# A change to a kernel

A Trainium2 kernel in raw Bass. Each change is traced through the code before it is run; then its result is given, and at the end why.

## The inputs

From the reference program:

~~~python
D_MODEL = 1024
BATCH = 1
SEQ = 256
DEPTH = 2
D_RNN = D_MODEL
N_LRU_BLOCKS = 8
LRU_BLOCK = D_RNN // N_LRU_BLOCKS
CONV_WIDTH = 4
CONV_PAD_LEFT = 1
LRU_C = 8.0
HEAD_DIM = 64
HEADS_PER_GROUP = 4
WINDOWS = (128, 512, 2048)
DILATIONS = (1, 4, 16)
N_GROUPS = len(WINDOWS)
N_ATT_HEADS = N_GROUPS * HEADS_PER_GROUP
ATT_WIDTH = N_ATT_HEADS * HEAD_DIM
ATT_OUT = HEADS_PER_GROUP * HEAD_DIM
ROT_DIM = HEAD_DIM // 4
ROPE_THETA = 500000.0
BAND_BLOCK = 64
N_BRANCHES = 2
IN_WIDTH = 2 * D_RNN + 3 * ATT_WIDTH + N_BRANCHES * D_MODEL
D_FF = 2816
N_EXPERTS = 8
TOP_K = 2
D_EXPERT = 3584
N_DENSE = (DEPTH + 1) // 2
N_MOE = DEPTH // 2
RMS_EPS = 1e-6
kernel_name = "hybrid_rglru_dilated_attn_moe_encoder"
_drawn_inputs = setup_inputs
def setup_inputs(seed: int = 0) -> dict:
    key = jax.random.key(seed)
    ks = jax.random.split(key, 24)
    f32 = jnp.float32
    def nrm(k, shape, fan_in):
        return jax.random.normal(k, shape, f32) * (fan_in ** -0.5)
    u = jax.random.uniform(ks[10], (DEPTH, 2, D_RNN), f32, 0.9, 0.999)
    a0 = u ** (1.0 / LRU_C)
    lru_lambda = jnp.log(a0) - jnp.log1p(-a0)
    return {
        "x": jax.random.normal(ks[0], (BATCH, SEQ, D_MODEL), f32),
        "norm_mix_g": 1.0 + 0.02 * jax.random.normal(ks[1], (DEPTH, D_MODEL), f32),
        "w_in": nrm(ks[2], (DEPTH, D_MODEL, IN_WIDTH), D_MODEL),
        "conv_w": nrm(ks[3], (DEPTH, CONV_WIDTH, D_RNN), CONV_WIDTH),
        "conv_b": 0.02 * jax.random.normal(ks[4], (DEPTH, D_RNN), f32),
        "w_rgate": nrm(ks[5], (DEPTH, 2, N_LRU_BLOCKS, LRU_BLOCK, LRU_BLOCK), LRU_BLOCK),
        "b_rgate": 0.02 * jax.random.normal(ks[6], (DEPTH, 2, D_RNN), f32),
        "w_igate": nrm(ks[7], (DEPTH, 2, N_LRU_BLOCKS, LRU_BLOCK, LRU_BLOCK), LRU_BLOCK),
        "b_igate": 0.02 * jax.random.normal(ks[8], (DEPTH, 2, D_RNN), f32),
        "lru_lambda": lru_lambda,
        "w_proj_lru": nrm(ks[11], (DEPTH, D_RNN, D_MODEL), D_RNN),
        "w_proj_att": nrm(ks[12], (DEPTH, ATT_OUT, D_MODEL), ATT_OUT),
        "w_out": nrm(ks[13], (DEPTH, D_MODEL, D_MODEL), D_MODEL),
        "norm_ffn_g": 1.0 + 0.02 * jax.random.normal(ks[14], (DEPTH, D_MODEL), f32),
        "w_dense_gate": nrm(ks[15], (N_DENSE, D_MODEL, D_FF), D_MODEL),
        "w_dense_up": nrm(ks[16], (N_DENSE, D_MODEL, D_FF), D_MODEL),
        "w_dense_down": nrm(ks[17], (N_DENSE, D_FF, D_MODEL), D_FF),
        "w_router": nrm(ks[18], (N_MOE, D_MODEL, N_EXPERTS), D_MODEL),
        "w_exp_gate": nrm(ks[19], (N_MOE, N_EXPERTS, D_MODEL, D_EXPERT), D_MODEL),
        "w_exp_up": nrm(ks[20], (N_MOE, N_EXPERTS, D_MODEL, D_EXPERT), D_MODEL),
        "w_exp_down": nrm(ks[21], (N_MOE, N_EXPERTS, D_EXPERT, D_MODEL), D_EXPERT),
        "final_norm_g": 1.0 + 0.02 * jax.random.normal(ks[22], (D_MODEL,), f32),
    }
def setup_inputs(seed=0):
    import zlib
    import numpy as np
    out = dict(_drawn_inputs(seed))
    spreads = {}
    factors = {'b_rgate': 3.326, 'b_igate': 2.945, 'final_norm_g': 2.824}
    for name, (base, spread) in spreads.items():
        noise = np.random.default_rng([zlib.crc32(name.encode()), seed]).standard_normal(out[name].shape)
        drawn = base * np.exp(spread * noise) if base else spread * noise
        out[name] = __import__('jax').numpy.asarray(drawn.astype(out[name].dtype))
    for name, factor in factors.items():
        out[name] = (out[name] * factor).astype(out[name].dtype)
    return out
~~~

## The kernel

This version passes the check below. Parts that the changes do not touch are left out, as marked.

~~~python
from contextlib import ExitStack
import numpy as np
import concourse.bass as bass
from concourse import mybir
F32 = mybir.dt.float32
F32R = mybir.dt.float32r
I32 = mybir.dt.int32
ALU = mybir.AluOpType
ACT = mybir.ActivationFunctionType
AX = mybir.AxisListType
P = 128
D = 1024
KT = D // P
T = 256
TB = T // P
DEPTH = 2
CB = 512
HEADS, SLOTS, GROUPS, DH = 12, 4, 3, 64
QK = 2 * HEADS * DH
VW = HEADS * DH
WINDOWS, DILATIONS = (128, 512, 2048), (1, 4, 16)
UNITS = TB * SLOTS
F_DENSE, F_EXP, EXPERTS = 2816, 3584, 8
EPS = 1e-6
SCALE = DH ** -0.5
NEG = -1e30
PART = 2048
HALF = PART // 2
R = 6
H = 4
LAG = 2
MIXER = ([(("x", n), "n", i) for i in range(2) for n in range(2)]
# ... lines 33 to 37 left out
DSTEPS = F_DENSE // CB
ESTEPS = F_EXP // CB
E_PARTS = 6 * ESTEPS
NPASS_TOKENS = P
def dense_order():
    out = []
    for c in range(DSTEPS + 1):
        kind, parts = ("n", 2) if c < DSTEPS else ("h", 1)
        step = [((w, c), kind, i) for w in ("gate", "up") for i in range(parts)]
        out += sorted(step, key=lambda part: part[2]) if c == 0 else step
        if c:
            out += [(("down", c - 1, n), "n", 0) for n in range(2)]
    return out[:-1] + [(("down", DSTEPS, 0), "s", 0)] + out[-1:]
def expert_order():
    out = []
    for c in range(ESTEPS):
        out += [("gate", c), ("up", c)]
        if 0 < c < ESTEPS - 2:
            out += [("down", c - 1)]
    return out + [("down", c) for c in range(ESTEPS - 3, ESTEPS)]
def schedule():
    steps = []
    def norm_half(k, n):
        steps.extend([("xg", k, n), ("sq", k, n)])
# ... lines 62 to 64 left out
    for L in range(DEPTH):
        side = {}
        def at(gap, *what):
            side.setdefault(gap, []).extend(what)
        if L == 0:
            for i in range(3):
                at(1.5 + i / 2, ("rate", i))
        at(3, ("evac", ("x", 0)))
        at(4, ("tx", 0), ("evac", ("x", 1)), ("conv", 0))
        at(5, ("tx", 1), ("lg", 0, 0), ("conv", 1))
        at(6, ("evac", ("qkv", 0)), ("conv", 2), ("lg", 0, 1))
        at(7, ("conv", 3), ("lg", 0, 2))
        at(8, ("evac", ("qkv", 1)), ("lg", 0, 3))
        for (d, hf), (tanh, decay, root, scan) in zip(
                ((0, 0), (0, 1), (1, 0), (1, 1)),
                ((8, 8.5, 9.5, 10), (10.5, 11, 12, 12.5), (13.5, 14, 15, 15.5), (16, 16.5, 17, 17.5))):
            at(tanh, ("la", d, hf))
            at(decay, ("le", d, hf))
            at(root, ("lb", d, hf))
            at(scan, ("ls", d, hf))
        at(10, ("evac", ("qkv", 2)), ("rope",))
        at(12, ("evac", ("qkv", 3)), ("lg", 1, 0))
        at(12.5, ("lg", 1, 1))
        at(13, ("evac", ("qkv", 4)), ("lg", 1, 2))
        at(14.5, ("lg", 1, 3))
        at(15, ("evac", ("y", 0)))
        at(15.5, ("ty", 0))
        at(17, ("evac", ("y", 1)))
        at(17.5, ("ty", 1))
        at(18, ("tq", 0), ("tq", 1))
        at(18.5, ("tq", 2), ("tq", 3))
        at(19, ("tq", 4), ("tq", 5), ("evac", ("g1", 0)))
        for i, gap in enumerate((19.5, 20, 20.5, 21.5, 22, 22.5, 23.5, 24, 24.5, 25.5)):
            stages = [("av", i - 2), ("ap", i - 1), ("as", i)]
            at(gap, *(s for s in stages if 0 <= s[1] < UNITS))
        at(21, ("evac", ("g1", 1)), ("lf", 0))
        at(22, ("lf", 1))
        at(23, ("evac", ("g0", 0)), ("lf", 2))
        at(24, ("lf", 3))
        at(25, ("evac", ("g0", 1)))
        at(26, ("ta",))
# ... lines 106 to 148 left out
STEPS = schedule()
def tables():
# ... lines 151 to 153 left out
    for L in range(DEPTH):
# ... lines 155 to 157 left out
    for j, (key, kind, i, width) in enumerate(todo):
# ... lines 159 to 161 left out
        if key not in kinds:
# ... lines 163 to 168 left out
                    p = ring[width] % width
                    ring[width] += 1
                pair[key].append(p)
                freed[key].append(uses[p])
                uses[p] += TB
    turn, n = {}, 0
    count = {"tn": 2, "tx": 2, "ty": 2, "tq": 1, "ap": 2, "av": 1, "ta": 1, "tm": 2, "th": 2}
    for s in STEPS:
        if s[0] in count:
            turn[s] = n
            n += count[s[0]]
    return half_at, last_half, pair, freed, kinds, turn, n, 2 * len(todo)
HALF_AT, LAST_HALF, PAIR, FREED, KIND, TURN, N_TURN, N_HALF = tables()
STATIC_PARTS = N_HALF // 2
TOTAL_PARTS = STATIC_PARTS + EXPERTS * E_PARTS
assert E_PARTS % R == 0 and (2 * E_PARTS) % H == 0
C_ID, C_IOTA, C_BEFORE, C_ONES = 0, P, 2 * P, 3 * P
C_MASK = 4 * P
C_COS = C_MASK + TB * GROUPS * T
C_SIN = C_COS + TB * 8
C_LOW = C_SIN + TB * 8
C_END = C_LOW + EXPERTS * EXPERTS
V_CONVW = 0
V_CONVB = V_CONVW + DEPTH * 4 * KT
V_BR = V_CONVB + DEPTH * KT
V_BI = V_BR + DEPTH * 2 * KT
V_LAM = V_BI + DEPTH * 2 * KT
V_ROUTER = V_LAM + DEPTH * 2 * KT
V_END = V_ROUTER + KT * EXPERTS
E_AT = {key: 4 * i for i, key in enumerate(expert_order())}
E_HALVES = 2 * E_PARTS
AT_COMBINE = [E_AT["up", 0] + 2 + 4 * i for i in range(4)]
AT_SLOT = E_AT["down", 0] + 6
AT_SELECT = AT_SLOT + 2
AT_HID = [E_AT["up", c + 1] for c in range(ESTEPS - 2)] + [E_AT["down", c] for c in
                                                          range(ESTEPS - 3, ESTEPS - 1)]
AT_GATHER = [E_AT["down", ESTEPS - 2] + 2 + j for j in range(2)]
E_USE = {what: n for n, (_, what) in enumerate(sorted(
    [(h, ("combine", i)) for i, h in enumerate(AT_COMBINE)] + [(AT_SLOT, ("slot", 0))]
    + [(h, ("hid", c)) for c, h in enumerate(AT_HID)] + [(h, ("gather", j)) for j, h in enumerate(AT_GATHER)]))}
E_TURNS = len(E_USE)
assert E_TURNS % 2 == 0
def build(nc, stream, gates_w, x_in, norms, consts_in, vecs_in, out):
    with ExitStack() as ctx:
        def keep(name, shape, dt=F32, into=ctx):
            return into.enter_context(nc.sbuf_tensor(name, shape, dt))
        def sem(name):
            return ctx.enter_context(nc.semaphore(name))
# ... lines 217 to 222 left out
        xn = keep("xn", [P, TB, D])
# ... lines 224 to 226 left out
        NC = DEPTH * 2 * KT
        rate = keep("rate", [P, 3, NC])
        small = keep("small", [P, 64])
        with ExitStack() as m:
            wg = keep("wg", [P, 2, 2, KT, P], into=m)
        with ExitStack() as m:
            sm = keep("sm", [P, 2, GROUPS * T], into=m)
            pt = keep("pt", [P, 2 * GROUPS, P], into=m)
            att = keep("att", [P, TB, T], into=m)
            att_hi = keep("att_hi", [P, 2, T], F32R, m)
            att_lo = keep("att_lo", [P, 2, T], F32R, m)
        keep("wg_place", [P, 4 * KT * P])
        arena = ExitStack()
        with arena:
            qk = keep("qk", [P, TB, QK], into=arena)
            v = keep("v", [P, TB, VW], into=arena)
# ... lines 243 to 283 left out
            share = keep("share", [P, TB, EXPERTS + 2], into=m)
            most = keep("most", [P, 2], into=m)
            most_i = keep("most_i", [P, 2], I32, m)
        bank = [ctx.enter_context(nc.psum_tensor(f"bank{i}", [P, CB], F32)) for i in range(4)]
        mid = ctx.enter_context(nc.psum_tensor("mid", [P, 2, CB], F32))
        turn = [ctx.enter_context(nc.psum_tensor(f"turn{i}", [P, CB], F32)) for i in range(2)]
        def acc(p, b):
            return mid[:, b, :] if p == 2 else bank[2 * p + b][:, :]
        ident = const[:, C_ID:C_ID + P]
        iota = const[:, C_IOTA:C_IOTA + P]
        before = const[:, C_BEFORE:C_BEFORE + P]
        ones = const[:, C_ONES:C_ONES + P]
        band = const[:, C_MASK:C_COS].rearrange("p (b k) -> p b k", b=TB)
# ... lines 297 to 305 left out
        ms, sd, rstd = (small[:, 2 * i:2 * i + 2] for i in range(3))
        mx, nm, rs, rr = (small[:, 8 + 2 * i:10 + 2 * i] for i in range(4))
# ... lines 308 to 319 left out
        turned = sem("turned")
        turn_hi = sem("turn_hi")
        turn_free = [sem(f"turn_free{i}") for i in range(2)]
# ... lines 323 to 340 left out
        gelu_ready = sem("gelu_ready")
        lru_full = sem("lru_full")
        lru_hi_ready = sem("lru_hi_ready")
        lru_ready = sem("lru_ready")
        nm_ready = sem("neg_max_ready")
        p_ready = sem("probs_ready")
        merged = sem("merged")
        silu_ready = sem("silu_ready")
        xn_hi_ready = sem("xn_hi_ready")
        xn_lo_ready = sem("xn_lo_ready")
        rw_ready = sem("router_weights_ready")
        logit_full = sem("logits_full")
        logit_rows = sem("logit_rows")
# ... lines 354 to 369 left out
        def product_done(eng, key):
            eng.wait_ge(used, LAST_HALF[key])
        def bank_full(eng, idx):
            eng.wait_ge(turned, idx + 1)
        def bank_read(eng, idx):
            eng.wait_ge(turn_free[idx % 2], idx // 2 + 1)
        def split_hi(act, h, e=0):
            part = h // 2
            if h % 2 == 0:
                act.wait_ge(landed[part % R], 16 * (part // R + 1) + e * (16 * E_PARTS // R))
            if h >= H:
                act.wait_ge(used, h - H + 1 + e * 2 * E_PARTS)
            lo = (h % 2) * HALF
            nc.scalar.activation(w_hi[:, h % H, :], raw[:, part % R, lo:lo + HALF],
                                 ACT.Copy).then_inc(hi_ready, 1)
        def split_lo(dve, h, e=0):
            part = h // 2
            lo = (h % 2) * HALF
            dve.wait_ge(hi_ready, h + 1 + e * 2 * E_PARTS)
            nc.vector.tensor_tensor(w_lo[:, h % H, :], raw[:, part % R, lo:lo + HALF],
                                    w_hi[:, h % H, :].bitcast(F32), ALU.subtract).then_inc(lo_ready, 1)
        def mm3(out_, s_hi, s_lo, wh, wl, start, stop):
            nc.tensor.matmul(out_, s_hi, wh, start=start, stop=False)
            nc.tensor.matmul(out_, s_hi, wl, start=False, stop=False)
            return nc.tensor.matmul(out_, s_lo, wh, start=False, stop=stop)
        def half_of(key, part):
            return HALF_AT[key, part]
        def scans_done(L, d, hf):
            return (L * 2 + d) * KT + 4 * (hf + 1)
        def evac_value(key, n=0):
            return FREED[key][n] + TB
        def evacuated(eng, key, n=0):
            eng.wait_ge(pair_free[PAIR[key][n]], evac_value(key, n))
        def mid_before(L, use):
            lru = min(use, 8)
            at_ = use - lru
            return L * 16 + use, L * (8 * 4 + 8) + 4 * lru + at_
        def xslice(n):
            return slice(n * CB, (n + 1) * CB)
        def x_done(eng, k, n, b):
            L = (k - 1) // 2
            if k == 0:
                eng.wait_ge(s_x[n], 16)
                return
            if k % 2:
                key = (L, ("out", n))
            else:
                key = (L, ("down", DSTEPS, 0) if n == 0 else ("down", DSTEPS - 1, 1))
            eng.wait_ge(pair_free[PAIR[key][0]], FREED[key][0] + b + 1)
# ... lines 419 to 422 left out
        def _(sp):
            def load(slot_, part, group):
                sp.dma_start(raw[:, slot_, :], stream[part, :, :]).then_inc(landed[slot_], 16)
            def load_x(n):
                sp.dma_start(x[:, :, xslice(n)], x_in.rearrange("(b p) d -> p b d", p=P)[:, :, xslice(n)]
                             ).then_inc(s_x[n], 16)
# ... lines 429 to 438 left out
            for part in range(TOTAL_PARTS // R * R, TOTAL_PARTS + 1):
                sp.wait_ge(lo_ready, 2 * (part - R + 1))
                load(part % R, part, 0)
            sp.wait_ge(route_ready, 1)
# ... lines 443 to 455 left out
        def _(pool):
            def load_gain(k):
                pool.dma_start(gain[:, :], norms[k:k + 1, :].to_broadcast([P, D])).then_inc(s_gain, 16)
# ... lines 459 to 461 left out
            for s in STEPS:
# ... lines 463 to 475 left out
                elif s[0] == "rope":
                    L = s[1]
# ... lines 478 to 482 left out
                    NH = QK // DH
# ... lines 484 to 487 left out
                    W = TB * NH * 8
# ... lines 489 to 497 left out
        def _(act):
# ... lines 499 to 501 left out
            def turn_high(dst, src, idx):
                bank_full(act, idx)
                nc.scalar.activation(dst, src, ACT.Copy).then_inc(turn_hi, 1)
                hi[0] += 1
            ahead = [0]
            def split_half():
                split_hi(act, ahead[0])
                ahead[0] += 1
            def square(k, n, b, place):
                if n == 0 and b == 0 and k:
                    act.wait_ge(ms_ready, k)
                nc.scalar.activation(place, x[:, b, xslice(n)], ACT.Square,
                                     accum_out=ss[:, n, b:b + 1]).then_inc(sq_sum, 1)
            def deviation(k):
                act.wait_ge(ms_ready, k + 1)
                nc.scalar.activation(sd, ms, ACT.Sqrt).then_inc(sd_ready, 1)
            for s in STEPS:
# ... lines 519 to 542 left out
                elif kind == "evac":
# ... lines 544 to 547 left out
                    if what in ("x", "y", "qkv"):
# ... lines 549 to 558 left out
                        nc.scalar.activation(dst, acc(p, 0)[:, 0:w], ACT.Copy,
                                             scale=rstd[:, 0:1]).then_inc(pair_free[p], 1)
                    elif what in ("g0", "g1"):
                        product_done(act, key)
# ... lines 563 to 567 left out
                        for b in range(TB):
                            dst = qk[:, b, xslice(n)] if what == "g1" else sg0[:, b, xslice(n)]
                            nc.scalar.activation(dst, acc(p, b), ACT.Sigmoid,
                                                 scale=rstd[:, b:b + 1]).then_inc(pair_free[p], 1)
                    elif what == "gate":
                        product_done(act, key)
# ... lines 574 to 581 left out
                elif kind == "ty":
                    _, L, c = s
                    for k in range(2):
# ... lines 585 to 587 left out
                        nc.scalar.activation(gy[:, n:n + 2, :],
                                             turn[idx % 2][:, :].rearrange("p (n t) -> p n t", n=2),
                                             ACT.Gelu_apprx_tanh).then_inc(turn_free[idx % 2], 1)
                elif kind == "lg":
                    _, L, d, pr = s
# ... lines 593 to 600 left out
                elif kind == "la":
# ... lines 602 to 605 left out
                    else:
                        act.wait_ge(scanned, 4 * k)
                    act.wait_ge(mid_free, mid_before(L, d * 4 + 2 * hf + 1)[1] + 4)
                    for q in range(4):
                        n = 4 * hf + q
# ... lines 611 to 624 left out
                elif kind == "lb":
                    nc.scalar.activation(root[:, :, :], root[:, :, :], ACT.Sqrt).then_inc(sq_ready, 1)
                elif kind == "lf":
                    _, L, pr = s
# ... lines 629 to 631 left out
                elif kind == "tq" and s[2] % 2 == 0:
                    idx = TURN[s]
                    bank_full(act, idx)
                    act.wait_ge(scanned, scans_done(s[1], 1, 1))
                    nc.scalar.activation(qkT[:, s[2], :, :],
                                         turn[idx % 2][:, :].rearrange("p (a t) -> p a t", a=2),
                                         ACT.Copy).then_inc(turn_free[idx % 2], 1)
                elif kind == "as":
                    _, L, u = s
                    k = 8 * L + u
                    act.wait_ge(nm_ready, k + 1)
                    nc.scalar.activation(sm[:, u % 2, :], sm[:, u % 2, :], ACT.Exp,
                                         bias=nm[:, u % 2:u % 2 + 1], scale=SCALE,
                                         accum_out=rs[:, u % 2:u % 2 + 1]).then_inc(p_ready, 1)
                elif kind == "ap":
                    idx = TURN[s]
                    bank_full(act, idx)
                    nc.scalar.activation(pt[:, 0:4, :],
                                         turn[idx % 2][:, :].rearrange("p (a t) -> p a t", a=4),
                                         ACT.Copy).then_inc(turn_free[idx % 2], 1)
                elif kind == "ta":
                    turn_high(att_hi[:, :, :],
                              turn[TURN[s] % 2][:, :].rearrange("p (a t) -> p a t", a=2), TURN[s])
                elif kind == "tm":
# ... lines 656 to 670 left out
            for b in range(TB):
                nc.scalar.activation(xn_hi[:, b, :], xn[:, b, :], ACT.Copy,
                                     scale=rstd[:, b:b + 1]).then_inc(xn_hi_ready, 1)
            act.wait_ge(top_ready, 1)
            nc.scalar.activation(lg[:, :, :], lg[:, :, :], ACT.Exp).then_inc(share_exp, 1)
            def experts(pas):
                t0 = T0 + pas * (2 + EXPERTS * E_TURNS + 4)
                h0 = H0 + pas * EXPERTS * E_HALVES
                def full(idx, e):
                    act.wait_ge(turned, idx + 1 + e * E_TURNS)
                def gather_hi(first, j, e):
                    full(first + j, e)
                    nc.scalar.activation(g_hi[:, 4 * j:4 * j + 4, :],
                                         turn[(first + j) % 2][:, :].rearrange("p (k t) -> p k t", k=4),
                                         ACT.Copy).then_inc(g_hi_ready, 1)
                def output_hi(n, e):
                    act.wait_ge(used, h0 + e * E_HALVES)
                    nc.scalar.activation(y_hi[:, xslice(n)], mid[:, n, :], ACT.Copy).then_inc(y_hi_ready, 1)
                for j in range(2):
                    gather_hi(t0, j, 0)
# ... lines 691 to 724 left out
        def _(pe):
            def turn_bank(idx):
                if idx >= 2:
                    pe.wait_ge(turn_free[idx % 2], idx // 2)
                return turn[idx % 2]
            def gemm(key, part, hh, s_hi, s_lo):
# ... lines 731 to 735 left out
                if part == 0 and hh == 0:
                    for n in range(width):
                        if FREED[key][n]:
                            pe.wait_ge(pair_free[PAIR[key][n]], FREED[key][n])
                    if key[1] == ("lru", 0):
                        pe.wait_ge(mid_free, mid_before(key[0], 8 + UNITS)[1])
                h = half_of(key, part) + hh
                pe.wait_ge(lo_ready, h + 1)
                for k in range(kts):
                    kt = k if kind == "s" else (part * 2 + hh) * kts + k
                    for n in range(width) if kind != "s" else (hh,):
                        o = k * cols if kind == "s" else (k * width + n) * cols
                        wh = w_hi[:, h % H, o:o + cols]
# ... lines 749 to 756 left out
            for s in STEPS:
                kind = s[0]
                if kind == "tn":
                    _, k, j = s
                    for b in range(TB):
# ... lines 762 to 764 left out
                        for q in range(4):
                            kt = 4 * j + q
                            ins = nc.tensor.transpose(t_[:, q * P:(q + 1) * P],
                                                      xn[:, b, kt * P:(kt + 1) * P], ident)
                        ins.then_inc(turned, 1)
                    a_from[j] = TURN[s]
                elif kind == "G":
# ... lines 772 to 790 left out
                elif kind in ("tx", "ty"):
                    _, L, c = s
                    evacuated(pe, (L, ("x" if kind == "tx" else "y", c)))
                    for k in range(2):
                        idx = TURN[s] + k
                        t_ = turn_bank(idx)
                        for q in range(2):
                            n = 4 * c + 2 * k + q
                            for b in range(TB):
                                ins = nc.tensor.transpose(t_[:, q * T + b * P:q * T + (b + 1) * P],
                                                          xn[:, b, n * P:(n + 1) * P], ident)
                        ins.then_inc(turned, 1)
                elif kind == "lg":
                    _, L, d, pr = s
# ... lines 805 to 815 left out
                elif kind == "tq":
# ... lines 817 to 820 left out
                    for a in range(2):
                        for b in range(TB):
                            o = a * (QK // 2) + j * P
                            ins = nc.tensor.transpose(t_[:, a * T + b * P:a * T + (b + 1) * P],
                                                      qk[:, b, o:o + P], ident)
                    ins.then_inc(turned, 1)
                elif kind == "as":
                    _, L, u = s
# ... lines 829 to 836 left out
                        head = g * SLOTS + sl
                        o = DH * (head % 2)
                        ins = nc.tensor.matmul(flat[:, g * T:(g + 1) * T],
                                               qkT[o:o + DH, head // 2, 0, b * P:(b + 1) * P],
                                               qkT[o:o + DH, head // 2, 1, :], start=True, stop=True)
                    ins.then_inc(mid_full, 1)
                elif kind == "ap":
                    _, L, u = s
                    pe.wait_ge(p_ready, 8 * L + u + 1)
                    for i, n in enumerate((4, 2)):
                        idx = TURN[s] + i
                        t_ = turn_bank(idx)
                        for k in range(n):
                            o = (4 * i + k) * P
                            ins = nc.tensor.transpose(t_[:, k * P:(k + 1) * P], sm[:, u % 2, o:o + P], ident)
                        ins.then_inc(turned, 1)
                elif kind == "av":
                    _, L, u = s
                    b, sl = u // SLOTS, u % SLOTS
                    for i in range(2):
                        bank_read(pe, TURN[("ap", L, u)] + i)
                    idx = TURN[s]
                    t_ = turn_bank(idx)
                    for i in range(2 * GROUPS):
                        g, kb = i // 2, i % 2
                        o = (g * SLOTS + sl) * DH
                        ins = nc.tensor.matmul(t_[:, 0:DH], pt[:, i, :], v[:, kb, o:o + DH],
                                               start=i == 0, stop=i == 2 * GROUPS - 1)
                    ins.then_inc(turned, 1)
                elif kind == "ta":
                    _, L = s
                    for u in range(6, 8):
                        bank_read(pe, TURN[("av", L, u)])
                    idx = TURN[s]
                    t_ = turn_bank(idx)
                    for a in range(2):
                        for b in range(TB):
                            ins = nc.tensor.transpose(t_[:, a * T + b * P:a * T + (b + 1) * P],
                                                      att[:, b, a * P:(a + 1) * P], ident)
                    ins.then_inc(turned, 1)
                elif kind == "tm":
                    _, L, j = s
                    pe.wait_ge(merged, 2 * L + j + 1)
                    for b in range(TB):
                        idx = TURN[s] + b
                        t_ = turn_bank(idx)
                        for k in range(4):
                            kt = 4 * j + k
                            ins = nc.tensor.transpose(t_[:, k * P:(k + 1) * P],
                                                      qk[:, b, kt * P:(kt + 1) * P], ident)
                        ins.then_inc(turned, 1)
                    a_from[j] = TURN[s]
                elif kind == "th":
# ... lines 890 to 892 left out
                    for b in range(TB):
                        idx = TURN[s] + b
                        t_ = turn_bank(idx)
                        for k in range(w):
                            ins = nc.tensor.transpose(t_[:, k * P:(k + 1) * P],
                                                      hid[c % 2][:, b, k * P:(k + 1) * P], ident)
                        ins.then_inc(turned, 1)
            pe.wait_ge(rw_ready, 2)
            for kt in range(KT):
# ... lines 902 to 920 left out
            def wait_turn(idx, e):
                pe.wait_ge(turn_free[idx % 2], idx // 2 + e * (E_TURNS // 2))
                return turn[idx % 2]
            def read_out(idx, e):
                pe.wait_ge(turn_free[idx % 2], idx // 2 + 1 + e * (E_TURNS // 2))
            def gather(idx, j, e):
                t_ = wait_turn(idx + j, e)
                for k in range(4):
                    kt = 4 * j + k
                    for i, (src, b) in enumerate([(s_, b) for b in range(TB) for s_ in (xn_hi, xn_lo)]):
                        ins = nc.tensor.matmul(t_[:, k * P:(k + 1) * P], src[:, b, kt * P:(kt + 1) * P],
                                               sel[:, b, :], start=i == 0, stop=i == 2 * TB - 1)
                ins.then_inc(turned, 1)
            def combine(idx, i, e):
                b, n = i // 2, i % 2
                t_ = wait_turn(idx, e)
                nc.tensor.matmul(t_[:, :], selT[:, b * P:(b + 1) * P], y_hi[:, xslice(n)],
                                 start=True, stop=False)
                nc.tensor.matmul(t_[:, :], selT[:, b * P:(b + 1) * P], y_lo[:, xslice(n)],
                                 start=False, stop=True).then_inc(turned, 1)
            def experts(pas):
                g0 = pas * (EXPERTS + 1)
# ... lines 943 to 949 left out
                with pe.Fori(0, EXPERTS) as e:
                    for i in range(E_HALVES):
# ... lines 952 to 956 left out
                        if i == AT_SLOT:
                            t_ = wait_turn(tl + E_USE["slot", 0], e)
                            for b in range(TB):
                                ins = nc.tensor.transpose(t_[:, b * P:(b + 1) * P],
                                                          sel[:, b, :].bitcast(F32), ident)
                            ins.then_inc(turned, 1)
                        for c in range(ESTEPS):
                            if i == AT_HID[c]:
                                t_ = wait_turn(tl + E_USE["hid", c], e)
                                pe.wait_ge(e_hid, s0 + c + 1 + e * ESTEPS)
                                for k in range(4):
# ... lines 968 to 1005 left out
        def _(dve):
            links = [0]
            hi = [0]
            def link(ins):
                ins.then_inc(chain, 1)
                links[0] += 1
                dve.wait_ge(chain, links[0])
            def turn_low(dst, dst_hi, src, idx):
                hi[0] += 1
                dve.wait_ge(turn_hi, hi[0])
                nc.vector.tensor_tensor(dst, src, dst_hi.bitcast(F32),
                                        ALU.subtract).then_inc(turn_free[idx % 2], 1)
            def inverse_deviation(k):
                dve.wait_ge(sq_sum, 4 * (k + 1))
                link(nc.vector.tensor_tensor(ms, ss[:, 0, :], ss[:, 1, :], ALU.add))
                nc.vector.tensor_scalar(ms, ms, 1.0 / D, EPS, ALU.mult, ALU.add).then_inc(ms_ready, 1)
                dve.wait_ge(sd_ready, k + 1)
                nc.vector.reciprocal(rstd, sd).then_inc(rstd_ready, 1)
                dve.wait_ge(rstd_ready, k + 1)
            def rates(stage):
                r0, r1, r2 = rate[:, 0, :], rate[:, 1, :], rate[:, 2, :]
                TERMS = 9
# ... lines 1028 to 1051 left out
            def split_half():
                split_lo(dve, ahead[0])
                ahead[0] += 1
            last_sum = {}
            for s in STEPS:
# ... lines 1057 to 1145 left out
                elif kind == "tx":
                    _, L, c = s
                    for k in range(2):
# ... lines 1149 to 1151 left out
                        nc.vector.tensor_copy(xT[:, n:n + 2, 1:T + 1],
                                              turn[idx % 2][:, :].rearrange("p (n t) -> p n t", n=2)
                                              ).then_inc(turn_free[idx % 2], 1)
                elif kind == "conv":
                    _, L, pr = s
# ... lines 1157 to 1186 left out
                elif kind == "router":
                    dve.wait_ge(rw_ready, 1)
                    nc.vector.tensor_tensor(rw[:, 1, :], router, rw[:, 0, :].bitcast(F32),
                                            ALU.subtract).then_inc(rw_ready, 1)
                elif kind == "ls":
                    _, L, d, hf = s
# ... lines 1193 to 1207 left out
                elif kind == "lf":
# ... lines 1209 to 1216 left out
                    nc.vector.tensor_tensor(lru_lo[:, 2 * pr:2 * pr + 2, :], y2,
                                            lru_hi[:, 2 * pr:2 * pr + 2, :].bitcast(F32),
                                            ALU.subtract).then_inc(lru_ready, 1)
                elif kind == "tq" and s[2] % 2 == 1:
                    idx = TURN[s]
                    bank_full(dve, idx)
                    dve.wait_ge(scanned, scans_done(s[1], 1, 1))
                    nc.vector.tensor_copy(qkT[:, s[2], :, :],
                                          turn[idx % 2][:, :].rearrange("p (a t) -> p a t", a=2)
                                          ).then_inc(turn_free[idx % 2], 1)
                elif kind == "as":
                    _, L, u = s
                    b = u // SLOTS
                    uses, frees = mid_before(L, 8 + u)
                    dve.wait_ge(mid_full, uses + 1)
                    if u >= 2:
                        bank_full(dve, TURN[("ap", L, u - 2)] + 1)
                        bank_read(dve, TURN[("av", L, u - 2)])
                    flat = mid[:, :, :].rearrange("p a c -> p (a c)")
                    nc.vector.tensor_tensor_reduce(out=sm[:, u % 2, :], in0=flat[:, 0:GROUPS * T],
                                                   in1=band[:, b, :], scale=1.0, scalar=NEG, op0=ALU.add,
                                                   op1=ALU.max,
                                                   accum_out=mx[:, u % 2:u % 2 + 1]).then_inc(mid_free, 1)
                    dve.wait_ge(mid_free, frees + 1)
                    nc.vector.tensor_scalar(nm[:, u % 2:u % 2 + 1], mx[:, u % 2:u % 2 + 1], -SCALE, None,
                                            ALU.mult).then_inc(nm_ready, 1)
                elif kind == "ap":
                    _, L, u = s
                    idx = TURN[s] + 1
                    bank_full(dve, idx)
                    nc.vector.tensor_copy(pt[:, 4:6, :],
                                          turn[idx % 2][:, 0:2 * P].rearrange("p (a t) -> p a t", a=2)
                                          ).then_inc(turn_free[idx % 2], 1)
                    dve.wait_ge(p_ready, 8 * L + u + 1)
                    link(nc.vector.reciprocal(rr[:, u % 2:u % 2 + 1], rs[:, u % 2:u % 2 + 1]))
                elif kind == "av":
                    _, L, u = s
                    b, sl = u // SLOTS, u % SLOTS
                    idx = TURN[s]
                    bank_full(dve, idx)
                    nc.vector.tensor_scalar(att[:, b, sl * DH:(sl + 1) * DH], turn[idx % 2][:, 0:DH],
                                            rr[:, u % 2:u % 2 + 1], None,
                                            ALU.mult).then_inc(turn_free[idx % 2], 1)
                elif kind == "ta":
                    turn_low(att_lo[:, :, :], att_hi[:, :, :],
                             turn[TURN[s] % 2][:, :].rearrange("p (a t) -> p a t", a=2), TURN[s])
                elif kind == "tm":
                    j = s[2]
                    for b in range(TB):
# ... lines 1266 to 1271 left out
                    w = 4 if c < DSTEPS else 2
                    for b in range(TB):
                        idx = TURN[s] + b
                        r_ = (slice(None), slice(0, w), slice(b * P, (b + 1) * P))
                        turn_low(hT_lo[c % 2][r_], hT_hi[c % 2][r_],
                                 turn[idx % 2][:, 0:w * P].rearrange("p (k t) -> p k t", k=w), idx)
            for b in range(TB):
                dve.wait_ge(xn_hi_ready, b + 1)
                nc.vector.scalar_tensor_tensor(out=xn_lo[:, b, :], in0=xn[:, b, :], scalar=rstd[:, b:b + 1],
                                               in1=xn_hi[:, b, :].bitcast(F32), op0=ALU.mult,
                                               op1=ALU.subtract).then_inc(xn_lo_ready, 1)
            nc.vector.memset(y_hi[:, :].bitcast(F32), 0.0).then_inc(chain, 1)
            nc.vector.memset(y_lo[:, :].bitcast(F32), 0.0).then_inc(chain, 1)
            nc.vector.memset(selT[:, :].bitcast(F32), 0.0).then_inc(chain, 1)
            nc.vector.memset(slot[:, :, :], -1.0).then_inc(chain, 1)
            links[0] += 4
            dve.wait_ge(chain, links[0])
            nc.vector.memset(share[:, :, :], 0.0).then_inc(y_ready, 2)
            dve.wait_ge(y_ready, 2)
            dve.wait_ge(logit_full, 1)
            nc.vector.tensor_copy(lgT[:, :], mid[0:EXPERTS, 0, 0:T]).then_inc(logit_rows, 1)
            dve.wait_ge(logit_full, 2)
            for b in range(TB):
                nc.vector.tensor_scalar(lg[:, b, :], mid[:, 1, b * EXPERTS:(b + 1) * EXPERTS],
                                        rstd[:, b:b + 1], None, ALU.mult).then_inc(chain, 1)
            links[0] += TB
            dve.wait_ge(chain, links[0])
# ... lines 1299 to 1310 left out
            link(nc.vector.tensor_reduce(mask[:, :, :], cmp_[:, :, :, :], AX.X, ALU.add))
            nc.vector.tensor_scalar(mask[:, :, :], mask[:, :, :], 1.5, None, ALU.is_lt).then_inc(mask_ready, 1)
            for b in range(TB):
                ins = nc.vector.tensor_scalar(lg[:, b, :], lg[:, b, :], top[:, b, 0:1], None, ALU.subtract)
                ins.then_inc(chain, 1) if b == 0 else ins.then_inc(top_ready, 1)
            links[0] += 1
            dve.wait_ge(mask_ready, 1)
            dve.wait_ge(rank_full, 1)
            ranks = slot[:, :, 1:EXPERTS + 1]
            link(nc.vector.tensor_scalar(ranks, mid[:, :, 0:EXPERTS], 1.0, None, ALU.add))
            link(nc.vector.tensor_tensor(ranks, ranks, mask[:, :, :], ALU.mult))
            link(nc.vector.tensor_scalar(ranks, ranks, -1.0, None, ALU.add))
            def select(col):
                for b in range(TB):
                    nc.vector.tensor_scalar(sel[:, b, :], iota, slot[:, b, col], None,
                                            ALU.is_equal).then_inc(sel_ready, 1)
            for b in range(TB):
                dve.wait_ge(xn_lo_ready, b + 1)
            select(slice(1, 2))
            link(nc.vector.tensor_reduce(most[:, 0:1], bank[0][:, 0:EXPERTS], AX.X, ALU.max))
# ... lines 1331 to 1338 left out
            def experts(pas):
# ... lines 1340 to 1343 left out
                def gather_lo(first, j, n):
                    dve.wait_ge(g_hi_ready, n)
                    nc.vector.tensor_tensor(g_lo[:, 4 * j:4 * j + 4, :],
                                            turn[(first + j) % 2][:, :].rearrange("p (k t) -> p k t", k=4),
                                            g_hi[:, 4 * j:4 * j + 4, :].bitcast(F32),
                                            ALU.subtract).then_inc(turn_free[(first + j) % 2], 1)
                def output_lo(n, e):
                    dve.wait_ge(y_hi_ready, 2 * g0 + n + 1 + e * 2)
                    nc.vector.tensor_tensor(y_lo[:, xslice(n)], mid[:, n, :], y_hi[:, xslice(n)].bitcast(F32),
                                            ALU.subtract).then_inc(y_ready, 1)
                def add_output(idx, i, e, col):
                    b, n = i // 2, i % 2
                    dve.wait_ge(turned, idx + 1 + e * E_TURNS)
                    xs = x[:, b, xslice(n)]
                    nc.vector.scalar_tensor_tensor(out=xs, in0=turn[idx % 2][:, :], scalar=share[:, b, col],
                                                   in1=xs, op0=ALU.mult,
                                                   op1=ALU.add).then_inc(turn_free[idx % 2], 1)
                if pas:
                    select(slice(1, 2))
# ... lines 1363 to 1365 left out
                with dve.Fori(0, EXPERTS) as e:
                    for i in range(E_HALVES):
# ... lines 1368 to 1374 left out
                        if i == AT_SLOT:
                            idx = tl + E_USE["slot", 0]
                            dve.wait_ge(turned, idx + 1 + e * E_TURNS)
                            nc.vector.tensor_copy(selT[:, :], turn[idx % 2][:, 0:T]
                                                  ).then_inc(turn_free[idx % 2], 1)
                        if i == AT_SELECT:
                            select(bass.ds(e + 2, 1))
                        for c in range(ESTEPS):
# ... lines 1383 to 1387 left out
                            if i == AT_HID[c]:
                                idx = tl + E_USE["hid", c]
                                dve.wait_ge(eT_hi_ready, s0 + c + 1 + e * ESTEPS)
                                nc.vector.tensor_tensor(eT_lo[c % 2][:, :, :],
                                                        turn[idx % 2][:, :].rearrange("p (k t) -> p k t", k=4),
                                                        eT_hi[c % 2][:, :, :].bitcast(F32),
                                                        ALU.subtract).then_inc(turn_free[idx % 2], 1)
                        for j in range(2):
                            if i == AT_GATHER[j]:
# ... lines 1397 to 1418 left out
def pack_cols(w, kt, cols):
    return w.reshape(kt, P, cols).transpose(1, 0, 2)
def part_of(w, kind, i):
    if kind == "s":
        return pack_cols(w, 2, D).reshape(P, 2, 2, CB).transpose(0, 2, 1, 3).reshape(P, PART)
    kt = {"n": 4, "h": 8, "w": 2}[kind]
    return pack_cols(w[i * kt * P:(i + 1) * kt * P], kt, w.shape[1]).reshape(P, PART)
# ... lines 1426 to 1428 left out
    def put(*part):
        nonlocal n
        out[n] = part_of(*part)
        n += 1
    g0 = 2 * D + 3 * VW
    for L in range(DEPTH):
        w_in = inp["w_in"][L]
        for (what, i), kind, part in MIXER:
# ... lines 1437 to 1496 left out
def by_channel(a):
    a = a.reshape(a.shape[:-1] + (a.shape[-1] // P, P))
    return np.moveaxis(a, -1, 0).reshape(P, -1)
def kernel(**inputs):
# ... lines 1501 to 1516 left out
    aps = [nc.dram_tensor(f"in_{k}", a.shape, mybir.dt.from_np(a.dtype), kind="ExternalInput").ap()
           for k, a in arrays.items()]
    out = nc.dram_tensor("out_x", (T, D), F32, kind="ExternalOutput").ap()
# ... lines 1520 to 1523 left out
~~~

## The check

Each version is built for the chip and then run in the instruction-level simulator with its race detector on. The run must end, and the outputs must be finite and agree with the reference within bounds. A version can fail by a data race, a semaphore race, a deadlock, NaN or inf, wrong values, a read of memory that it has not written, or a refusal by the build. The simulator fills memory that was never written with NaN and refuses most reads of bytes that still belong to an earlier tile.

## Change 1, to the kernel above

~~~diff
--- before.py
+++ after.py
@@ -75,13 +75,6 @@
         at(6, ("evac", ("qkv", 0)), ("conv", 2), ("lg", 0, 1))
         at(7, ("conv", 3), ("lg", 0, 2))
         at(8, ("evac", ("qkv", 1)), ("lg", 0, 3))
-        for (d, hf), (tanh, decay, root, scan) in zip(
-                ((0, 0), (0, 1), (1, 0), (1, 1)),
-                ((8, 8.5, 9.5, 10), (10.5, 11, 12, 12.5), (13.5, 14, 15, 15.5), (16, 16.5, 17, 17.5))):
-            at(tanh, ("la", d, hf))
-            at(decay, ("le", d, hf))
-            at(root, ("lb", d, hf))
-            at(scan, ("ls", d, hf))
         at(10, ("evac", ("qkv", 2)), ("rope",))
         at(12, ("evac", ("qkv", 3)), ("lg", 1, 0))
         at(12.5, ("lg", 1, 1))
@@ -91,12 +84,19 @@
         at(15.5, ("ty", 0))
         at(17, ("evac", ("y", 1)))
         at(17.5, ("ty", 1))
+        for (d, hf), (tanh, decay, root, scan) in zip(
+                ((0, 0), (0, 1), (1, 0), (1, 1)),
+                ((8, 8.5, 9.5, 10), (10.5, 11, 12, 12.5), (13.5, 14, 15, 15.5), (16, 16.5, 17, 17.5))):
+            at(tanh, ("la", d, hf))
+            at(decay, ("le", d, hf))
+            at(root, ("lb", d, hf))
+            at(scan, ("ls", d, hf))
         at(18, ("tq", 0), ("tq", 1))
         at(18.5, ("tq", 2), ("tq", 3))
         at(19, ("tq", 4), ("tq", 5), ("evac", ("g1", 0)))
-        for i, gap in enumerate((19.5, 20, 20.5, 21.5, 22, 22.5, 23.5, 24, 24.5, 25.5)):
-            stages = [("av", i - 2), ("ap", i - 1), ("as", i)]
-            at(gap, *(s for s in stages if 0 <= s[1] < UNITS))
+        for i in range(UNITS + 3):
+            stages = [("ap", i - 2), ("as", i), ("av", i - 3), ("aq", i - 2), ("am", i)]
+            at(19.5 + i / 2, *(s for s in stages if 0 <= s[1] < UNITS))
         at(21, ("evac", ("g1", 1)), ("lf", 0))
         at(22, ("lf", 1))
         at(23, ("evac", ("g0", 0)), ("lf", 2))
@@ -172,7 +172,7 @@
                 freed[key].append(uses[p])
                 uses[p] += TB
     turn, n = {}, 0
-    count = {"tn": 2, "tx": 2, "ty": 2, "tq": 1, "ap": 2, "av": 1, "ta": 1, "tm": 2, "th": 2}
+    count = {"tn": 2, "tx": 2, "ty": 2, "tq": 1, "ap": 1, "aq": 1, "av": 1, "ta": 1, "tm": 2, "th": 2}
     for s in STEPS:
         if s[0] in count:
             turn[s] = n
@@ -231,8 +231,10 @@
             wg = keep("wg", [P, 2, 2, KT, P], into=m)
         with ExitStack() as m:
             sm = keep("sm", [P, 2, GROUPS * T], into=m)
-            pt = keep("pt", [P, 2 * GROUPS, P], into=m)
+            pt = [keep("pt0", [P, 2 * GROUPS, P], into=m)]
             att = keep("att", [P, TB, T], into=m)
+            with ExitStack() as m2:
+                pt.append(keep("pt1", [P, 2 * GROUPS, P], into=m2))
             att_hi = keep("att_hi", [P, 2, T], F32R, m)
             att_lo = keep("att_lo", [P, 2, T], F32R, m)
         keep("wg_place", [P, 4 * KT * P])
@@ -636,7 +638,7 @@
                     nc.scalar.activation(qkT[:, s[2], :, :],
                                          turn[idx % 2][:, :].rearrange("p (a t) -> p a t", a=2),
                                          ACT.Copy).then_inc(turn_free[idx % 2], 1)
-                elif kind == "as":
+                elif kind == "am":
                     _, L, u = s
                     k = 8 * L + u
                     act.wait_ge(nm_ready, k + 1)
@@ -646,7 +648,7 @@
                 elif kind == "ap":
                     idx = TURN[s]
                     bank_full(act, idx)
-                    nc.scalar.activation(pt[:, 0:4, :],
+                    nc.scalar.activation(pt[s[2] % 2][:, 0:4, :],
                                          turn[idx % 2][:, :].rearrange("p (a t) -> p a t", a=4),
                                          ACT.Copy).then_inc(turn_free[idx % 2], 1)
                 elif kind == "ta":
@@ -840,27 +842,25 @@
                                                qkT[o:o + DH, head // 2, 0, b * P:(b + 1) * P],
                                                qkT[o:o + DH, head // 2, 1, :], start=True, stop=True)
                     ins.then_inc(mid_full, 1)
-                elif kind == "ap":
+                elif kind in ("ap", "aq"):
                     _, L, u = s
                     pe.wait_ge(p_ready, 8 * L + u + 1)
-                    for i, n in enumerate((4, 2)):
-                        idx = TURN[s] + i
-                        t_ = turn_bank(idx)
-                        for k in range(n):
-                            o = (4 * i + k) * P
-                            ins = nc.tensor.transpose(t_[:, k * P:(k + 1) * P], sm[:, u % 2, o:o + P], ident)
-                        ins.then_inc(turned, 1)
+                    t_ = turn_bank(TURN[s])
+                    for k, c in enumerate(range(4) if kind == "ap" else range(4, 2 * GROUPS)):
+                        ins = nc.tensor.transpose(t_[:, k * P:(k + 1) * P], sm[:, u % 2, c * P:(c + 1) * P],
+                                                  ident)
+                    ins.then_inc(turned, 1)
                 elif kind == "av":
                     _, L, u = s
                     b, sl = u // SLOTS, u % SLOTS
-                    for i in range(2):
-                        bank_read(pe, TURN[("ap", L, u)] + i)
+                    for part in ("ap", "aq"):
+                        bank_read(pe, TURN[(part, L, u)])
                     idx = TURN[s]
                     t_ = turn_bank(idx)
                     for i in range(2 * GROUPS):
                         g, kb = i // 2, i % 2
                         o = (g * SLOTS + sl) * DH
-                        ins = nc.tensor.matmul(t_[:, 0:DH], pt[:, i, :], v[:, kb, o:o + DH],
+                        ins = nc.tensor.matmul(t_[:, 0:DH], pt[u % 2][:, i, :], v[:, kb, o:o + DH],
                                                start=i == 0, stop=i == 2 * GROUPS - 1)
                     ins.then_inc(turned, 1)
                 elif kind == "ta":
@@ -1224,14 +1224,13 @@
                     nc.vector.tensor_copy(qkT[:, s[2], :, :],
                                           turn[idx % 2][:, :].rearrange("p (a t) -> p a t", a=2)
                                           ).then_inc(turn_free[idx % 2], 1)
-                elif kind == "as":
+                elif kind == "am":
                     _, L, u = s
                     b = u // SLOTS
                     uses, frees = mid_before(L, 8 + u)
                     dve.wait_ge(mid_full, uses + 1)
                     if u >= 2:
-                        bank_full(dve, TURN[("ap", L, u - 2)] + 1)
-                        bank_read(dve, TURN[("av", L, u - 2)])
+                        bank_full(dve, TURN[("aq", L, u - 2)])
                     flat = mid[:, :, :].rearrange("p a c -> p (a c)")
                     nc.vector.tensor_tensor_reduce(out=sm[:, u % 2, :], in0=flat[:, 0:GROUPS * T],
                                                    in1=band[:, b, :], scale=1.0, scalar=NEG, op0=ALU.add,
@@ -1240,11 +1239,11 @@
                     dve.wait_ge(mid_free, frees + 1)
                     nc.vector.tensor_scalar(nm[:, u % 2:u % 2 + 1], mx[:, u % 2:u % 2 + 1], -SCALE, None,
                                             ALU.mult).then_inc(nm_ready, 1)
-                elif kind == "ap":
+                elif kind == "aq":
                     _, L, u = s
-                    idx = TURN[s] + 1
+                    idx = TURN[s]
                     bank_full(dve, idx)
-                    nc.vector.tensor_copy(pt[:, 4:6, :],
+                    nc.vector.tensor_copy(pt[u % 2][:, 4:6, :],
                                           turn[idx % 2][:, 0:2 * P].rearrange("p (a t) -> p a t", a=2)
                                           ).then_inc(turn_free[idx % 2], 1)
                     dve.wait_ge(p_ready, 8 * L + u + 1)
@@ -1275,11 +1274,6 @@
                         r_ = (slice(None), slice(0, w), slice(b * P, (b + 1) * P))
                         turn_low(hT_lo[c % 2][r_], hT_hi[c % 2][r_],
                                  turn[idx % 2][:, 0:w * P].rearrange("p (k t) -> p k t", k=w), idx)
-            for b in range(TB):
-                dve.wait_ge(xn_hi_ready, b + 1)
-                nc.vector.scalar_tensor_tensor(out=xn_lo[:, b, :], in0=xn[:, b, :], scalar=rstd[:, b:b + 1],
-                                               in1=xn_hi[:, b, :].bitcast(F32), op0=ALU.mult,
-                                               op1=ALU.subtract).then_inc(xn_lo_ready, 1)
             nc.vector.memset(y_hi[:, :].bitcast(F32), 0.0).then_inc(chain, 1)
             nc.vector.memset(y_lo[:, :].bitcast(F32), 0.0).then_inc(chain, 1)
             nc.vector.memset(selT[:, :].bitcast(F32), 0.0).then_inc(chain, 1)
@@ -1315,6 +1309,11 @@
                 ins.then_inc(chain, 1) if b == 0 else ins.then_inc(top_ready, 1)
             links[0] += 1
             dve.wait_ge(mask_ready, 1)
+            for b in range(TB):
+                dve.wait_ge(xn_hi_ready, b + 1)
+                nc.vector.scalar_tensor_tensor(out=xn_lo[:, b, :], in0=xn[:, b, :], scalar=rstd[:, b:b + 1],
+                                               in1=xn_hi[:, b, :].bitcast(F32), op0=ALU.mult,
+                                               op1=ALU.subtract).then_inc(xn_lo_ready, 1)
             dve.wait_ge(rank_full, 1)
             ranks = slot[:, :, 1:EXPERTS + 1]
             link(nc.vector.tensor_scalar(ranks, mid[:, :, 0:EXPERTS], 1.0, None, ALU.add))
~~~

### Trace

1. Hunks in order.
 - `schedule`: the `la/le/lb/ls` loop moves below the `ty` lines, so it comes later within shared gaps. The attention loop becomes 11 trips at 19.5 + i/2 with order `ap(i-2), as(i), av(i-3), aq(i-2), am(i)`.
 - `tables`: `ap` takes one turn bank and `aq` one.
 - Buffers: `pt` becomes `pt0` and `pt1`; `pt1` shares bytes with `att_hi`/`att_lo`.
 - ACT: the Exp moves to `am`; `ap` writes `pt[u % 2]`.
 - PE: `ap`/`aq` are split; `av` reads `pt[u % 2]`.
 - DVE: `as` becomes `am` and loses `bank_read(dve, TURN[("av", L, u - 2)])`; `ap` becomes `aq`.
 - DVE tail: the `xn_lo` loop moves from before the memsets to after the `mask_ready` wait.

2. Gap reorder. Shared gaps are 8, 10, 12, 12.5, 15, 15.5, 17 and 17.5. At 8, `lg` already preceded `la`. At 12.5, `lg(1,1)` now precedes `ls(0,1)`. Could gate data be overwritten early? `la` handles tiles `n = 4 * hf + q` and waits for pair `2*hf+1`, so `hf=1` uses pairs 2 and 3. `lg(1,1)` is pair 1, which belongs to `hf=0`, and `ls(0,0)` is at gap 10. `lg(1,2)` is at 13, still after `ls(0,1)`. The bodies at 593-600 and 1193-1207 are left out; nothing printed is broken by the swap. At 15.5 and 17.5 `ty` works on `xn` and `gy`, while `ls` supplies `scanned`; `tq` at 18 still follows every `ls`.

3. Space. `sm` is 2*768*4 = 6144 B, `pt0` 3072, `att` 2048, giving 11264. `pt1` takes 11264-14336. After `m2` closes, `att_hi` takes 11264-13312 and `att_lo` 13312-15360. `wg_place` reserves 4*8*128*4 = 16384 B, so the union fits.

4. Turn banks. With a=ap, q=aq, v=av, trips 2, 3 and 4 give a0 q0 a1 v0 q1 a2 v1 q2. Relative slots are 0..7, alternating banks. Trips 8, 9, 10 end a6 v5 q6 a7 v6 q7 v7. The total stays 8*3 = 24, so later parity is unchanged. `turn_bank(idx)` waits for the release of idx-2: a1 waits on a0 (ACT), v0 on q0 (DVE), q1 on a1 (ACT), a2 on v0 (DVE), v7 on v6 (DVE). Both ACT and DVE raise one `turn_free`, but each raise follows a PE write that waited for the preceding raise on that bank. The counts are therefore serial, and no wait can be met by another increment.

5. Can the new order hang? At a middle trip i=4, PE runs a2 (needs `p_ready` of unit 2 and v0 read), as4 (needs `mid` free from am3; its exact wait line is left out), v1 (needs a1 and q1 read), q2 (needs a2 read). ACT runs ap2, then am4. DVE runs av1, aq2, am4. ACT's am4 waits for DVE's `nm_ready`; DVE's aq2 waits for PE's q2, which needs ACT's ap2, placed before am4 on ACT. DVE's am4 needs q2 turned and as4 done, both earlier. Every dependency points backwards in the step list. Trip 0 has only as0/am0, trip 10 only av7.

6. `pt` reuse. ACT's ap(u) writes `pt[u % 2]`, last read by av(u-2). The PE order is v0, q1, a2, so `bank_full` for a2 implies v0's turn. The Trainium skill states that matmuls start and complete in program order, so v0's read is over. aq2 comes later still. Reading side: av(u) has `bank_read` for both ap(u) and aq(u), so all six blocks were written. With only one `pt`, a1 would have overwritten unit 0 before v0; the parity index answers that.

7. `pt1` against `att_hi`/`att_lo`. Last read of `pt1` is v7. ACT writes `att_hi` in `ta` after `bank_full` of `ta`, and PE issues `ta` after v7; DVE writes `att_lo` after `turn_hi`. In layer 1, the first `pt1` write is ap(1), after a turn that PE issued behind layer 0's projection. The earlier tenant `wg` is read by `lg` matmuls, ahead of those transposes. The reload of `wg` must follow the reads of `att_hi`, which follow every use of `pt1`; its own line is left out.

8. The dropped `bank_read` of av(u-2). Which buffer relied on it?
 - `sm[u%2]`: PE readers are ap and aq of u-2. `bank_full(dve, TURN[("aq", L, u - 2)])` covers aq and, by PE order, ap.
 - `rs[u%2]`: DVE's reciprocal in aq(u-2) is linked before am(u), and Exp waits for `nm_ready`.
 - `nm` and `mx`: aq(u-2) waits for `p_ready` of u-2, so the old Exp has read `nm`, and `nm_ready` came from the read of `mx`.
 - `rr[u%2]`: aq(u) overwrites what av(u-2) read. DVE waits for aq(u) turned; PE's ap(u) waited for av(u-2)'s `turn_free`. For u=2 that is a2 waiting on v0. The pair is ordered.

9. `rr` read-after-write: av(u) runs a trip after aq(u), whose reciprocal goes through `link`. `mid`: the reduce raises `mid_free` before `nm`, as before, and the next `as` overwrites `mid` only after it. ACT and DVE reading turn banks are on different banks from the one PE fills, because of the idx-2 wait.

10. Tail: the waits that leave the early spot are `xn_hi_ready` 1 and 2. Could the memsets of `y_hi`, `y_lo`, `selT` and `slot` now strike bytes still being read? Those names and their placement are largely left out (243-283). By this point DVE has gone through the last norm, whose `sq_sum` and `sd_ready` waits depend on finished `x`, hence on the last mixer products through `pair_free`. If the closing `tn` steps go through `turn_low`, `turn_hi` also covers the PE transposes. Old mixer buffers are thus dead; the printed lines show no live reader relying on the two removed waits.

11. Does moving `xn_lo` later close a cycle? DVE reaches it after `logit_full` and `mask_ready`. ACT writes `xn_hi` before waiting for `top_ready`, so `xn_hi_ready` does not depend on DVE there. The logits are scaled by `rstd` afterwards, so they do not look like readers of `xn_lo`; PE lines 902-920 are left out. The printed PE reader is `gather`, using `sel`, and DVE still waits for `xn_lo_ready` before `select(slice(1, 2))`. `rstd` and `xn` have no printed rewrite in between. `rank_full` waits only on `mask_ready` as far as shown.

12. Weighing. The riskiest new access is the ACT/DVE write to `pt[u % 2]` one trip ahead of `av`, closed by the parity index plus `bank_full` behind v(u-2). Next is the removed `av` wait, replaced for `rr` by the idx-2 rule in `turn_bank`. Remaining doubt sits in the left-out gate bodies and buffer map. No printed line leads to a failure, so a pass is expected.

Verdict before the run: it passes the check (chance of passing: 84 in 100).

### Result

The version passed the check.

## Why change 1 passed

A near version failed with a data race:

~~~text
PsumBankConflict: PSUM bank conflict (core 0): DVE READ(mid) and the earlier PE WRITE(mid) both use PSUM bank 5, partitions 0-31, and nothing orders them: the earlier instruction is PE instruction #653 and engine DVE is only synchronized with PE instructions through #635.
Prior Instruction I-3568 :  PE Matmult out=[dt.float32@mid_set+768:[[1024, 128], [1, 64]]] in=[dt.float32@v_set+1280:[[1536, 128], [1, 64]], dt.float32@pt_set+640:[[768, 128], [1, 128]]] start_tensor_calc=False stop_tensor_calc=True tile_size=(128, 128) tile_position=(0, 0)  update:S[unit_output_full]++1
[cut]
~~~

From that version to this one (the hunks that bear on the fault; 7 others are left out):

~~~diff
--- before.py
+++ after.py
@@ -96,5 +96,5 @@
         at(19, ("tq", 4), ("tq", 5), ("evac", ("g1", 0)))
         for i in range(UNITS + 3):
-            stages = [("av", i - 3), ("ap", i - 2), ("as", i)]
+            stages = [("ap", i - 2), ("as", i), ("av", i - 3), ("aq", i - 2), ("am", i)]
             at(19.5 + i / 2, *(s for s in stages if 0 <= s[1] < UNITS))
         at(21, ("evac", ("g1", 1)), ("lf", 0))
@@ -232,6 +232,8 @@
         with ExitStack() as m:
             sm = keep("sm", [P, 2, GROUPS * T], into=m)
-            pt = keep("pt", [P, 2 * GROUPS, P], into=m)
+            pt = [keep("pt0", [P, 2 * GROUPS, P], into=m)]
             att = keep("att", [P, TB, T], into=m)
+            with ExitStack() as m2:
+                pt.append(keep("pt1", [P, 2 * GROUPS, P], into=m2))
             att_hi = keep("att_hi", [P, 2, T], F32R, m)
             att_lo = keep("att_lo", [P, 2, T], F32R, m)
@@ -288,6 +290,4 @@
         mid = ctx.enter_context(nc.psum_tensor("mid", [P, 2, CB], F32))
         turn = [ctx.enter_context(nc.psum_tensor(f"turn{i}", [P, CB], F32)) for i in range(2)]
-        def unit_out(u):
-            return mid[:, 1, GROUPS * T - CB + DH * (u % 4):GROUPS * T - CB + DH * (u % 4 + 1)]
         def acc(p, b):
             return mid[:, b, :] if p == 2 else bank[2 * p + b][:, :]
@@ -846,30 +843,29 @@
                                                qkT[o:o + DH, head // 2, 1, :], start=True, stop=True)
                     ins.then_inc(mid_full, 1)
-                elif kind == "ap":
+                elif kind in ("ap", "aq"):
                     _, L, u = s
                     pe.wait_ge(p_ready, 8 * L + u + 1)
-                    for i, n in enumerate((4, 2)):
-                        idx = TURN[s] + i
-                        t_ = turn_bank(idx)
-                        for k in range(n):
-                            o = (4 * i + k) * P
-                            ins = nc.tensor.transpose(t_[:, k * P:(k + 1) * P], sm[:, u % 2, o:o + P], ident)
-                        ins.then_inc(turned, 1)
+                    t_ = turn_bank(TURN[s])
+                    for k, c in enumerate(range(4) if kind == "ap" else range(4, 2 * GROUPS)):
+                        ins = nc.tensor.transpose(t_[:, k * P:(k + 1) * P], sm[:, u % 2, c * P:(c + 1) * P],
+                                                  ident)
+                    ins.then_inc(turned, 1)
                 elif kind == "av":
                     _, L, u = s
                     b, sl = u // SLOTS, u % SLOTS
-                    for i in range(2):
-                        bank_read(pe, TURN[("ap", L, u)] + i)
-                    if u >= 4:
-                        pe.wait_ge(out_read, UNITS * L + u - 3)
+                    for part in ("ap", "aq"):
+                        bank_read(pe, TURN[(part, L, u)])
+                    idx = TURN[s]
+                    t_ = turn_bank(idx)
                     for i in range(2 * GROUPS):
                         g, kb = i // 2, i % 2
                         o = (g * SLOTS + sl) * DH
-                        ins = nc.tensor.matmul(unit_out(u), pt[:, i, :], v[:, kb, o:o + DH],
+                        ins = nc.tensor.matmul(t_[:, 0:DH], pt[u % 2][:, i, :], v[:, kb, o:o + DH],
                                                start=i == 0, stop=i == 2 * GROUPS - 1)
-                    ins.then_inc(out_full, 1)
+                    ins.then_inc(turned, 1)
                 elif kind == "ta":
                     _, L = s
-                    pe.wait_ge(out_read, UNITS * (L + 1))
+                    for u in range(6, 8):
+                        bank_read(pe, TURN[("av", L, u)])
                     idx = TURN[s]
                     t_ = turn_bank(idx)
@@ -1235,5 +1231,5 @@
                     dve.wait_ge(mid_full, uses + 1)
                     if u >= 2:
-                        bank_full(dve, TURN[("ap", L, u - 2)] + 1)
+                        bank_full(dve, TURN[("aq", L, u - 2)])
                     flat = mid[:, :, :].rearrange("p a c -> p (a c)")
                     nc.vector.tensor_tensor_reduce(out=sm[:, u % 2, :], in0=flat[:, 0:GROUPS * T],
@@ -1256,7 +1252,9 @@
                     _, L, u = s
                     b, sl = u // SLOTS, u % SLOTS
-                    dve.wait_ge(out_full, UNITS * L + u + 1)
-                    nc.vector.tensor_scalar(att[:, b, sl * DH:(sl + 1) * DH], unit_out(u),
-                                            rr[:, u % 2:u % 2 + 1], None, ALU.mult).then_inc(out_read, 1)
+                    idx = TURN[s]
+                    bank_full(dve, idx)
+                    nc.vector.tensor_scalar(att[:, b, sl * DH:(sl + 1) * DH], turn[idx % 2][:, 0:DH],
+                                            rr[:, u % 2:u % 2 + 1], None,
+                                            ALU.mult).then_inc(turn_free[idx % 2], 1)
                 elif kind == "ta":
                     turn_low(att_lo[:, :, :], att_hi[:, :, :],
~~~

The easiest break was pipelining `av` three trips behind `as` while DVE still reads scores from `mid`. It holds because `av` takes `t_ = turn_bank(idx)` and writes `t_[:, 0:DH]`, a bank `mid` does not share. Its release wait is `turn_free`. `pt[u % 2]`, filled behind `bank_full`, covers the second risk: `ap` now stands ahead of the preceding unit's `av`.

The near version wrote `unit_out(u)`, which for unit 0 or 4 starts at column GROUPS * T - CB = 256 of `mid`'s second bank. That is element 512 + 256 = 768, the message's `mid_set+768`, and the instruction raises `unit_output_full`. The score reduce reads `flat[:, 0:GROUPS * T]`, so columns 0 to 255 of that same bank. The columns are disjoint; the bank is not.

Likely pair: PE's `av` of unit 0 (or 4) against DVE's reduce of unit 2 (or 6). That `av` waits for `bank_read` of its `ap` turns and, from unit 4, for `out_read`. ACT (the first `ap` turn) and DVE (the second, and `out_read`) give these in `ap` or `av` stages that stand ahead of the reduce's, so nothing makes PE wait for the reduce, nor the reduce for PE's later `av`.

The deciding rule, conflict by bank and not by address, is in the message. The Trainium skill states it too: PE write and VectorE access on one bank and quadrant collide even at disjoint columns. A chip run of either version: not run.

The trace in hindsight. The forecast was right. Step 4 decided it: the slots a0 q0 a1 v0 q1 a2 v1 q2 recount as 0 to 7, and each idx-2 release is as stated, so `av` owns its bank. Step 6 closes the `pt` reuse, step 8 the removed `bank_read`. Steps 2, 5, 7, 9, 10 and 11 rest partly on left-out lines: the gate bodies, the wait in PE's `as`, the `wg` reload, the buffer map and the logits matmuls. The pass settles those doubts for the checker, not for the chip. The `mid` conflict was met only indirectly: step 9 covers the reuse of `mid` by the next `as`.

To carry over. When attention stages are skewed across units, check each matmul output's PSUM bank against every other engine's access that may overlap it, by bank rather than by column, and check that each single-copy operand buffer survives the new stage order.
